# A change to a kernel

A Trainium2 kernel in Tile. Each change is traced through the code before it is run; then its result is given, and at the end why.

## The inputs

From the reference program:

~~~python
D_MODEL = 1024
BATCH = 1
SEQ = 512
DEPTH = 1
GRID_W = 64
D_MIX = 256
N_BRANCH = 4
EPS = 1e-6
HY_ORDER = 2
HY_SHORT = 3
HY_BANDS = 16
HY_EMB = 2 * HY_BANDS + 1
HY_FFN = 64
HY_TARGET = 1e-2
HY_FAST_DECAY = 0.3
HY_SLOW_DECAY = 1.5
FN_GROUPS = 4
MLA_HEADS = 4
MLA_NOPE = 64
MLA_ROPE = 32
MLA_V = 64
MLA_Q_RANK = 256
MLA_KV_RANK = 128
ROPE_THETA = 10000.0
Q_BLOCK = 128
NA_HEADS = 4
NA_HEAD_DIM = D_MIX // NA_HEADS
NA_WIN_R = 8
NA_WIN_C = 16
N_EXPERTS = 16
EC_CAPACITY_FACTOR = 2
D_FF_EXPERT = 1024
PLE_DIM = 256
HY_COLS = 3 * D_MIX
FN_COLS = D_MIX
NA_COLS = 3 * D_MIX
GATE_COLS = N_BRANCH * D_MODEL
IN_SIZES = (HY_COLS, FN_COLS, MLA_Q_RANK, MLA_KV_RANK, MLA_ROPE, NA_COLS, GATE_COLS)
IN_COLS = sum(IN_SIZES)
kernel_name = "hybrid_hyena_fnet_mla_natten_ec_moe_encoder"
~~~

The reference program's inputs, by name, type and shape:

~~~text
x: float32 [1, 512, 1024]
p: float32 [1, 1, 512, 256]
norm1_g: float32 [1, 1024]
w_in: float32 [1, 1024, 6304]
b_gate: float32 [1, 4096]
hy_conv_w: float32 [1, 3, 768]
hy_conv_b: float32 [1, 768]
hf_w1: float32 [1, 33, 64]
hf_b1: float32 [1, 64]
hf_freq: float32 [1, 2, 64]
hf_w2: float32 [1, 64, 64]
hf_b2: float32 [1, 64]
hf_w3: float32 [1, 64, 1024]
hy_skip: float32 [1, 2, 256]
q_norm_g: float32 [1, 256]
w_uq: float32 [1, 256, 384]
kv_norm_g: float32 [1, 128]
w_ukv: float32 [1, 128, 512]
rpb: float32 [1, 4, 15, 31]
w_br: float32 [1, 4, 256, 1024]
w_out: float32 [1, 1024, 1024]
norm2_g: float32 [1, 1024]
w_router: float32 [1, 1024, 16]
w_e_gate: float32 [1, 16, 1024, 1024]
w_e_up: float32 [1, 16, 1024, 1024]
w_e_down: float32 [1, 16, 1024, 1024]
norm3_g: float32 [1, 1024]
w_ple_gate: float32 [1, 1024, 1024]
w_ple_proj: float32 [1, 256, 1024]
final_g: float32 [1024]
~~~

## The kernel

This version passes the check below. Parts that the changes do not touch are left out, as marked.

~~~python
import math
from contextlib import ExitStack, contextmanager, nullcontext
import numpy as np
import concourse.bass as bass
from concourse import mybir
F32 = mybir.dt.float32
F32R = mybir.dt.float32r
I32 = mybir.dt.int32
U32 = mybir.dt.uint32
AF = mybir.ActivationFunctionType
ALU = mybir.AluOpType
AX = mybir.AxisListType
PSUM = bass.MemoryType.PSUM
DRAM = bass.MemoryType.DRAM
D = 1024
T = 512
R, C = 8, 64
EPS = 1e-6
NEG = -1.0e30
TWO_PI_1 = 6.28125
TWO_PI_2 = float(np.float32(2 * math.pi - 6.28125))
TWO_PI_3 = float(np.float32(2 * math.pi - 6.28125 - float(np.float32(2 * math.pi - 6.28125))))
MAGIC = 12582912.0
PI_CLAMP = 3.1415925
TP = np.arange(T)
NAT = (TP % R) * C + TP // R
PAR = np.array([r * C + 2 * c2 + par for par in range(2) for c2 in range(32) for r in range(8)])
BIG = 14
HEAP = 26
MB = 11
NP = 14
LP = 100
FN = (2, 4)
XW = (1, 5, 7)
PW = (3,)
KS = 4
WARM = 4
SOLO = (14, 15)
AGAIN = {(1, 0): "y", (2, 3): "y", (2, 4): "m", (2, 5): "m"}
N_ALL = 14 * 12 - 9
TAIL = (5, 6, 7, 8, 9, 10, 11, 12) + (0, 1, 2, 3) + (13, 4, 5, 6) + (7,) + (8, 9, 10, 11, 12, 13, 4, 5) + (6, 8, 9, 10) + (11,)
HOLD = 4
SOON = 3
FAR = 4096.0
SM = {}
def _smalls_layout():
    off = 0
    for name, n in (("g1", 8), ("bg", 32), ("cw0", 6), ("cw1", 6), ("cw2", 6), ("cb", 6), ("sk", 4), ("qg", 2),
                    ("kg", 1), ("g3", 8), ("g2", 8), ("fr0", 1), ("fr1", 1), ("fb1", 1), ("fb2", 1)):
        SM[name] = (off, n)
        off += n
    return off
NSM = _smalls_layout()
def shape_constants():
    f = np.arange(256)
    c = {}
    tok = PAR.reshape(4, 128)
    ang = 2 * np.pi * (f[None, None, :] + 0.5) * tok[:, :, None] / 1024.0
    c["c_ht"] = np.concatenate([np.cos(ang), np.sin(ang)], axis=2)
    fi = f.reshape(2, 128)
    ai = 2 * np.pi * (fi[:, :, None] + 0.5) * PAR[None, None, :] / 1024.0
    c["c_hi"] = np.stack([np.cos(ai), np.sin(ai)], axis=2) / 512.0
    fo = np.array([r * C + cc for cc in range(C) for r in range(4)])
    af = 2 * np.pi * ((fo[None, None, :] * tok[:, :, None]) % 512) / 512.0
    c["c_ft"] = np.concatenate([np.cos(af), np.sin(af)], axis=2)
    a64 = 2 * np.pi * np.outer(np.arange(64), np.arange(64)) / 64.0
    sc = 1.0 / math.sqrt(512 * 64)
    cc64 = np.zeros((128, 256))
    for g in range(2):
        s = slice(64 * g, 64 * g + 64)
        cc64[s, 64 * g:64 * g + 64] = np.cos(a64) * sc
        cc64[s, 128 + 64 * g:128 + 64 * g + 64] = -np.sin(a64) * sc
    c["c_c64"] = cc64
    f32 = np.float32
    inv = (f32(10000.0) ** (-np.arange(0, 32, 2, dtype=f32) / f32(32))).astype(f32)
    ra = (np.arange(T, dtype=f32)[:, None] * inv).astype(f32)[NAT].T.astype(np.float64)
    co = np.concatenate([np.cos(ra), np.cos(ra)])
    si = np.concatenate([-np.sin(ra), np.sin(ra)])
    c["c_rope"] = np.stack([np.tile(co, (4, 1)), np.tile(si, (4, 1))], axis=1)
    t01 = np.linspace(0.0, 1.0, T, dtype=f32)
    bands = np.linspace(1e-4, 15, 16, dtype=f32)
    za = ((f32(2.0 * math.pi) * np.arange(T, dtype=f32))[:, None] * bands).astype(f32) / f32(T)
    z = np.concatenate([t01[:, None], np.cos(za.astype(np.float64)), -np.sin(za.astype(np.float64))], axis=1)
    c["c_z"] = z[PAR].T
    mx, mn = math.log(1e-2) / 0.3, math.log(1e-2) / 1.5
    dl = np.abs(np.linspace(mn, mx, 256, dtype=f32))
    win = np.exp(-(t01[:, None] * dl).astype(np.float64))
    wb = win.copy()
    wb[0] = 0.0
    c["c_win"] = np.stack([win, wb], axis=1)[PAR].reshape(4, 128, 512).transpose(1, 0, 2)
    q = np.arange(128)
    cl, rq = q // 8, q % 8
    masks = []
    for typ, c0, k0, nk in ((0, 0, 0, 24), (1, 16, 8, 32), (2, 48, 40, 24)):
        cq = c0 + cl
        cs = np.clip(cq - 8, 0, 48)
        ck = k0 + np.arange(nk)
        ok = (ck[None, :] >= cs[:, None]) & (ck[None, :] < cs[:, None] + 16)
        masks.append(np.repeat(np.where(ok, 0.0, NEG), 8, axis=1))
    c["c_mask"] = np.concatenate(masks, axis=1)
    c["c_id"] = np.eye(128)
    c["c_rev"] = np.kron(np.eye(2), np.eye(64)[::-1])
    c["c_nat"] = np.tile(NAT[None, :], (128, 1))
    return {k: np.ascontiguousarray(v, dtype=np.float32) for k, v in c.items()}
def layouts(inp):
    a = {k: np.asarray(v) for k, v in inp.items()}
    x = a["x"][0]
    o = {"x": x}
    o["xT"] = x[NAT].T.reshape(8, 128, T).transpose(1, 0, 2)
    w = a["w_in"][0]
    cols = list(range(0, 768)) + list(range(768, 1024)) + list(range(1024, 1280)) + list(range(1280, 1408))
    pe = np.arange(1408, 1440)
    sw = np.concatenate([pe[16:], pe[:16]])
    cols += list(pe) + list(sw) + list(pe) + list(sw)
    cols += list(range(1440, 2208)) + list(range(2208, 6304))
    wt = w[:, cols].reshape(8, 128, 50, 128).transpose(2, 1, 0, 3).reshape(50, 128, 1024)
    o["w_in"] = wt
    o["w_br"] = a["w_br"][0].reshape(4, 2, 128, 8, 128).transpose(0, 3, 2, 1, 4).reshape(32, 128, 256)
    wuq = a["w_uq"][0].reshape(256, 4, 96)
    nope = wuq[:, :, :64].reshape(256, 256)
    pe = wuq[:, :, 64:]
    pes = np.concatenate([pe[:, :, 16:], pe[:, :, :16]], axis=2)
    wq = np.concatenate([nope, pe.reshape(256, 128), pes.reshape(256, 128)], axis=1)
    o["w_uq"] = wq.reshape(2, 128, 512).transpose(1, 0, 2)
    wkv = a["w_ukv"][0].reshape(128, 4, 128)
    o["w_ukv"] = np.concatenate([wkv[:, :, :64].reshape(128, 256), wkv[:, :, 64:].reshape(128, 256)], axis=1)
    rp = a["rpb"][0]
    pad = np.zeros((4, 15 * 31 + 128), np.float32)
    pad[:, 64:64 + 465] = rp.reshape(4, 465)
    q = np.arange(128)
    cl, rq = q // 8, q % 8
    m, rk = np.arange(32), np.arange(8)
    idx = 64 + (rk[None, None, :] - rq[:, None, None] + 7) * 31 + (m[None, :, None] + 7 - cl[:, None, None])
    o["rpb"] = pad[:, idx].transpose(1, 0, 2, 3).reshape(128, 4, 256)
    o["w_out"] = a["w_out"][0].reshape(4, 2, 128, 2, 512).transpose(3, 0, 2, 1, 4).reshape(8, 128, 1024)
    sm = np.zeros((128, NSM), np.float32)
    def put(name, v):
        off, n = SM[name]
        v = np.asarray(v).reshape(n, -1).T
        sm[:v.shape[0], off:off + n] = v
    put("g1", a["norm1_g"][0])
# ... lines 142 to 162 left out
    gate, up = (a[k][0].reshape(16, 8, 128, 1024) for k in ("w_e_gate", "w_e_up"))
    o["w_gu"] = np.concatenate([gate, up], axis=3)
    o["w_dn"] = a["w_e_down"][0].reshape(16, 4, 2, 128, 1024).transpose(0, 1, 3, 2, 4).reshape(16, 4, 128, 2048)
    o["w_ple_gate"] = a["w_ple_gate"][0].reshape(8, 128, 1024)
# ... lines 167 to 171 left out
def in_order(tc, nc, mark, engine):
    last, on = None, False
    for i in list(nc.cur_bb.bb.instructions):
        if on and i.engine == engine:
            if last is not None:
                tc.add_manual_dep(i, last.name, mybir.DependencyInfo(
                    mybir.DependencyClass.NoSync, mybir.DependencyReason.DATA), reason="in order")
            last = i
        on = on or i is mark
def body(tc, nc, A, out):
    with ExitStack() as ctx:
        _body(ctx, tc, nc, A, out)
def _body(ctx, tc, nc, A, out):
    act, dve, pool, pe, sp = nc.scalar, nc.vector, nc.gpsimd, nc.tensor, nc.sync
    p0 = ctx.enter_context(tc.tile_pool(name="p0", bufs=1))
    dram = ctx.enter_context(tc.tile_pool(name="dram", bufs=1, space=DRAM))
    psum = ctx.enter_context(tc.tile_pool(name="psum", bufs=1, space=PSUM))
    NBANK = {"mm": 2, "pj": 1, "y": 1, "b": 2, "t": 2}
    def ps(tag):
        return psum.tile([128, 512], F32, name=f"ps_{tag}", tag=tag, bufs=NBANK[tag])
    sm = p0.tile([128, NSM], F32, name="sm")
    act.dma_start(sm, A["sm"])
    ident = p0.tile([128, 128], F32, name="ident")
    ones = p0.tile([128, 1], F32, name="ones")
    dve.memset(ones, 1.0)
    rfil = p0.tile([128, 4], F32, name="rfil")
    tiny = ctx.enter_context(tc.tile_pool(name="tiny", bufs=1))
    rbs = p0.tile([128, 512], F32, name="rbs")
    def S(name, i=0):
        o, n = SM[name]
        return sm[:, o + i:o + i + 1]
# ... lines 203 to 207 left out
    hbg = p0.tile([128, 32], F32, name="hbg")
    dve.tensor_scalar(hbg, sm[:, SM["bg"][0]:SM["bg"][0] + 32], 0.5, None, op0=ALU.mult)
    def small(n, tag, dt=F32, bufs=8):
        return tiny.tile([128, 16], dt, name=tag, tag=tag, bufs=bufs)[:, :n]
    def rows(ap, b):
        return bass.AP(tensor=ap.tensor, offset=ap.offset + b * 16 * D, ap=[[D, 16], [C * D, 8], [1, D]])
    def rstd(v, scale, out=None, tag="r", part=None):
        n = v.shape[1]
        ve = small(n, tag + "v", bufs=2)
        if part is None:
            dve.tensor_scalar(ve, v, scale, EPS, op0=ALU.mult, op1=ALU.add)
        else:
            dve.scalar_tensor_tensor(ve, v, scale, part, op0=ALU.mult, op1=ALU.add)
        i = small(n, tag + "i", I32, bufs=2)
# ... lines 222 to 227 left out
        for it in range(3):
            if n == 1:
                dve.scalar_tensor_tensor(t, y, ve, y, op0=ALU.mult, op1=ALU.mult)
            else:
                dve.tensor_mul(t, y, y)
                dve.scalar_tensor_tensor(t, t, -0.5, ve, op0=ALU.mult, op1=ALU.mult)
            y2 = y if it < 2 else out if out is not None else small(n, tag + "o", bufs=2)
            dve.scalar_tensor_tensor(y2, t, 1.5, y, op0=ALU.add, op1=ALU.mult)
            y = y2
        return y
    def row_bcast(r, tag="b"):
        p = ps(tag)
        for b in range(4):
            pe.matmul(p[:, b * 128:(b + 1) * 128], r[:, b:b + 1].to_broadcast([128, 128]), ident,
                      start=True, stop=True)
        return p
    ring = ctx.enter_context(tc.tile_pool(name="ring", bufs=3))
    mpool = ctx.enter_context(tc.tile_pool(name="mp", bufs=1))
    def MT(name, dt=F32):
        return mpool.tile([128, 512], dt, name=name, tag="m", bufs=MB)
    def YT(name, dt=F32R):
        return mpool.tile([128, 512], dt, name=name, tag="y", bufs=8)
    ctxL = ctx.enter_context(ExitStack())
    ctxR = ctx.enter_context(ExitStack())
    hpool = ctxL.enter_context(tc.tile_pool(name="hT", bufs=1))
    wsp = ctxL.enter_context(tc.tile_pool(name="wsplit", bufs=2))
    gp = ctxL.enter_context(tc.tile_pool(name="gp", bufs=1))
    rb = ctxL.enter_context(tc.tile_pool(name="rb", bufs=4))
    ctxB = ctxR.enter_context(ExitStack())
    pin = ctxB.enter_context(tc.tile_pool(name="pin", bufs=8, side="right"))
    heap = ctxB.enter_context(tc.tile_pool(name="heap", bufs=HEAP, side="right"))
    def H(name, dt=F32):
        return heap.tile([128, 512], dt, name=name, tag="h")
    def PIN(name):
        return pin.tile([128, 512], F32, name=name, tag="p")
    def U_():
        return gp.tile([128, 528], F32, name="U", tag="U", bufs=2)
    wq = {}
    spare = []
    def room():
        if not spare:
            t = ring.tile([128, 2048], F32, name="w", tag="w")
            spare.extend([t[:, 0:1024], t[:, 1024:2048]])
        return spare.pop(0)
    def wload(key, src):
        t = room()
        sp.dma_start(t, src)
        wq[key] = t
    def wsplit(key):
        raw = wq.pop(key)
        hi = wsp.tile([128, 1024], F32R, name="whi", tag="whi")
        act.copy(hi, raw)
        lo = wsp.tile([128, 1024], F32R, name="wlo", tag="wlo")
        (pool if key in PW else dve).tensor_sub(lo, raw, hi.bitcast(F32))
        return hi, lo
    def split(name, v, alloc=H, eng=dve):
        n, w = v.shape
        hi = (YT if name == "ht" else alloc)(name + "h", F32R)[0:n, 0:w]
        lo = (YT if name == "P" else MT if name == "M" else alloc)(name + "l", F32R)[0:n, 0:w]
        act.copy(hi, v)
        eng.tensor_sub(lo, v, hi.bitcast(F32))
        return hi, lo
    def mms(p, w, ws, m, ms, start, stop):
        mm3(p, w[0][:, ws], w[1][:, ws], m[0][:, ms], m[1][:, ms], start, stop)
# ... lines 292 to 297 left out
    hhi = [hpool.tile([128, 512], F32R, name=f"hhi{k}") for k in range(8)]
    hlo = [hpool.tile([128, 512], F32R, name=f"hlo{k}") for k in range(8)]
    xt_ = []
    for k in range(8):
        t = PIN("xk")
        sp.dma_start(t, A["xT"][:, k])
        if k in XW:
            wload(XW.index(k), A["w_in"][XW.index(k)])
# ... lines 306 to 315 left out
    for k in range(8):
        s2 = H("sq")
        act.activation(s2, xt_[k], AF.Square)
        if sq is None:
            sq = s2
        else:
            dve.tensor_add(sq, sq, s2)
    w3 = [H("w3a"), H("w3b")]
    for o in range(2):
        sp.dma_start(w3[o][0:64], A["hf_w3"][:, o * 512:(o + 1) * 512])
    win = []
    for i in range(4):
        t = YT("win", F32)
        sp.dma_start(t, A["c_win"][:, i])
        win.append(t)
    ht = []
    for i in range(4):
        t = H("ht")
        sp.dma_start(t, A["c_ht"][i])
        ht.append(t)
    for m in range(3, 6):
# ... lines 337 to 341 left out
    def sin_layer(p, fr, fb):
        a = H("sa")[0:64]
        dve.tensor_scalar(a, p, S(fb)[0:64], S(fr)[0:64], op0=ALU.add, op1=ALU.mult)
        k = H("sk")[0:64]
        dve.tensor_scalar(k, a, 1.0 / (2 * math.pi), MAGIC, op0=ALU.mult, op1=ALU.add)
        dve.tensor_scalar(k, k, MAGIC, None, op0=ALU.subtract)
        for c in (TWO_PI_1, TWO_PI_2, TWO_PI_3):
            dve.scalar_tensor_tensor(a, k, -c, a, op0=ALU.mult, op1=ALU.add)
        dve.tensor_scalar(a, a, PI_CLAMP, -PI_CLAMP, op0=ALU.min, op1=ALU.max)
        act.activation(a, a, AF.Sin)
        return a
    def mm3(p, whi, wlo, mhi, mlo, start, stop):
        pe.matmul(p, whi, mhi, start=start, stop=False)
        pe.matmul(p, whi, mlo, start=False, stop=False)
        pe.matmul(p, wlo, mhi, start=False, stop=stop)
    def proj(whi, wlo, tag="mm"):
        p = ps(tag)
        for k in range(8):
            s = slice(k * 128, (k + 1) * 128)
            mm3(p, whi[:, s], wlo[:, s], hhi[k], hlo[k], k == 0, k == 7)
        return p
    def proj_in(m, dst, view=None):
        p = proj(*(w01[m] if m < 3 else wsplit(m)), "pj" if m == 2 else "mm")
        if view is None:
            dve.tensor_mul(dst, p, rbs)
        else:
            dve.tensor_mul(view(dst), p.rearrange("p (c a r) -> p a c r", a=2, r=8),
                           rbs.rearrange("p (c a r) -> p a c r", a=2, r=8))
    UC = []
    for m in range(6):
        U = U_()
# ... lines 373 to 391 left out
        if m == FN[1]:
            p = ps("b")
            pe.matmul(p[0:64], w1[0:64, 64:128], h1, start=True, stop=True)
            h2 = split("h2", sin_layer(p[0:64], "fr1", "fb2"))
            w3 = [split("w3", w3[o][0:64]) for o in range(2)]
    ht = [split("ht", t) for t in ht]
    Pt, Mt = [], []
    prs = ps("t")
    for i in range(4):
        fb = []
        for o in range(2):
            p = ps("b")
            mms(p, h2, slice(i * 128, (i + 1) * 128), w3[o], slice(0, 512), True, True)
            f = H("fb")
            dve.tensor_mul(f, p, win[i])
            fb.append(f)
        P_, M_, Q_ = H("P"), H("M"), H("Q")
# ... lines 409 to 422 left out
    KR, KI = [], []
# ... lines 424 to 440 left out
    for fc in range(2):
        r = []
        for tab in range(2):
            t = H("hi")
            sp.dma_start(t, A["c_hi"][fc, :, tab])
            r.append(t)
        hi_t.append(r)
# ... lines 448 to 506 left out
    Y = {}
    @contextmanager
    def later(n):
        c = tc.cur_priority
        tc.cur_priority = c + n
        yield
        if n:
            tc.cur_priority = c
    def put_y(n, c, t):
        hi = YT("yh")
        act.copy(hi, t)
        lo = YT("yl")
        dve.tensor_sub(lo, t, hi.bitcast(F32))
        Y[n, c] = hi, lo
# ... lines 521 to 534 left out
    M = [MT(f"M{d}") for d in range(8)]
    first = [True] * 8
    def gates(n):
        wbr = []
        for d in range(8):
            wload(("g", n, d), A["w_in"][18 + n * 8 + d])
            t = rb.tile([128, 256], F32, name="wb", tag="wb")
            sp.dma_start(t, A["w_br"][n * 8 + d])
            wbr.append(t)
        for d in range(8):
            bh = rb.tile([128, 256], F32R, name="bh", tag="bh", bufs=2)
            act.copy(bh, wbr[d])
            bl = rb.tile([128, 256], F32R, name="bl", tag="bl", bufs=2)
            dve.tensor_sub(bl, wbr[d], bh.bitcast(F32))
            p = proj(*wsplit(("g", n, d)))
            g = gp.tile([128, 512], F32, name="sg", tag="sg", bufs=3)
# ... lines 551 to 556 left out
            if first[d]:
                dve.scalar_tensor_tensor(M[d], g, 1.0, q, op0=ALU.add, op1=ALU.mult)
                first[d] = False
            else:
                dve.scalar_tensor_tensor(g, g, 1.0, q, op0=ALU.add, op1=ALU.mult)
                dve.tensor_add(M[d], M[d], g)
# ... lines 563 to 565 left out
    for i in range(2):
        sp.dma_start(rpb[i].rearrange("p (h m) -> p h m", h=2), A["rpb"][:, 2 * i:2 * i + 2])
    mk = [H("mk0"), H("mk1")]
    sp.dma_start(mk[0][:, 0:448], A["c_mask"][:, 0:448])
    sp.dma_start(mk[1][:, 0:192], A["c_mask"][:, 448:640])
    BM = {}
    for typ, (m0, nk, mt, mo) in enumerate(((64, 192, 0, 0), (0, 256, 0, 192), (0, 192, 1, 0))):
        for pair in range(2):
            t = H("BM")
# ... lines 575 to 599 left out
    KB = ((0, 24, 0), (8, 32, 1), (24, 32, 1), (40, 24, 2))
    PIECES = (((0, 64, 0, 0), (64, 192, 1, 0)), ((0, 128, 1, 0), (128, 256, 2, 0)),
              ((0, 128, 2, 0), (128, 256, 3, 0)), ((0, 128, 3, 0), (128, 192, 0, 64)))
    for pair in range(2):
        py = ps("y")
        for b in range(4):
# ... lines 606 to 630 left out
            PTt = H("PTn")
            for i, (a0, a1, vc, ro) in enumerate(PIECES[b]):
                n = a1 - a0
                for hh in range(2):
                    o = i * 256 + hh * 128
                    pe.transpose(pt[0:ro + n, o:o + 128], sv[:, hh, a0 - ro:a1], ident)
                act.copy(PTt[ro:ro + n, i * 256:(i + 1) * 256], pt[ro:ro + n, i * 256:(i + 1) * 256])
            for i, (a0, a1, vc, ro) in enumerate(PIECES[b]):
                n = a1 - a0
                for hh in range(2):
# ... lines 641 to 649 left out
    for i in range(2):
        t = H("rope")
        sp.dma_start(t, A["c_rope"][:, i])
        rope.append(t)
    wuq = []
    for k in range(2):
        t = H("wuq")
        sp.dma_start(t, A["w_uq"][:, k])
        wuq.append(split("wuq", t))
    wukv = H("wukv")
    sp.dma_start(wukv, A["w_ukv"])
    wukv = split("wukv", wukv)
    cs_, sq_ = [], []
# ... lines 663 to 699 left out
    for m in range(4):
# ... lines 701 to 703 left out
        if m < 2:
            act.copy(qT[2 * m][0:64], p[0:64])
            act.copy(qT[2 * m + 1][0:64], p[64:128])
        else:
            t = H("qpe")
            dve.tensor_mul(t, p, rope[m - 2])
# ... lines 710 to 718 left out
    V = [H("V0"), H("V1")]
# ... lines 720 to 726 left out
    for pair in range(2):
        PT = {}
# ... lines 729 to 764 left out
    for i in range(4):
        t = H("ft")
        sp.dma_start(t, A["c_ft"][i])
        ft.append(split("ft", t))
    c64 = H("c64")
    sp.dma_start(c64[:, 0:256], A["c_c64"])
    c64 = split("c64", c64[:, 0:256])
    ut = []
# ... lines 773 to 808 left out
    xr = ctx.enter_context(tc.tile_pool(name="xr", bufs=1, side="right", reuse_waits="tile"))
    X = [xr.tile([128, D], F32, name=f"X{b}") for b in range(4)]
    nat = xr.tile([128, T], F32, name="nat")
    ia = xr.tile([128, 32], F32, name="ia")
    iap = xr.tile([128, 8], F32, name="iap")
    iai = xr.tile([128, 9], I32, name="iai")
    wr = xr.tile([128, 8, 16], F32, name="wr")
    soon = ctx.enter_context(tc.tile_pool(name="soon", bufs=SOON, side="right", reuse_waits="tile"))
    wo = ctxR.enter_context(tc.tile_pool(name="wo", bufs=8, side="right", reuse_waits="tile"))
    def load_out(half):
        r_ = []
        for kp in range(4):
            wload("o", A["w_out"][half * 4 + kp])
            raw = wq.pop("o")
            for kk in range(2):
                r = raw[:, kk * 512:(kk + 1) * 512]
                hi = wo.tile([128, 512], F32R, name="woh", tag="woh")
                act.copy(hi, r)
                lo = wo.tile([128, 512], F32R, name="wol", tag="wol")
# ... lines 828 to 832 left out
    for b in range(4):
        sp.dma_start(X[b], rows(A["x"], b))
    wout = [load_out(0)]
    ctxL.close()
    xl = ctx.enter_context(tc.tile_pool(name="xl", bufs=1, reuse_waits="tile"))
    def XH(name, dt=F32):
        return xl.tile([128, 512], dt, name=name, tag="x", bufs=8)
    xT = [[XH("xT"), XH("xT")] for b in range(4)]
    xe = xl.tile([128, D], F32, name="xe")
    grow = xl.tile([128, D], F32, name="grow")
    same = xl.tile([128, 64], F32, name="same")
    one = xl.tile([128, 128], F32, name="one")
    e6 = [xl.tile([128, 64], F32, name=f"e6{i}") for i in range(2)]
    wgp = ctx.enter_context(tc.tile_pool(name="wgp", bufs=4, reuse_waits="tile"))
    zp = ctx.enter_context(tc.tile_pool(name="zp", bufs=4, reuse_waits="tile"))
    h2d = dram.tile([T, D], F32, name="h2d")
    def ZT(name):
        return zp.tile([128, D], F32, name=name, tag="z")
    pT = ZT("pT")
    wpp = [ZT("wpp") for k in range(2)]
    def bcast_row(t, ap):
        act.dma_start(t, bass.AP(tensor=ap.tensor, offset=ap.offset, ap=[[0, 128], [1, D]]))
    MG = []
# ... lines 856 to 871 left out
    lgw = [xl.tile([128, 64], F32, name=f"lgw{i}") for i in range(2)]
    for i in range(2):
        dve.memset(lgw[i], 0.0)
    h2 = [rbs, MT("h2")]
    def last_rows(h):
        s = slice(h * 512, (h + 1) * 512)
        dve.scalar_tensor_tensor(h2[h], X[3][:, s], r2[:, 3:4], grow[:, s], op0=ALU.mult, op1=ALU.mult)
        act.dma_start(rows(h2d[:], 3)[:, :, s], h2[h])
    ss = small(8, "ss", bufs=1)
    r2 = small(4, "r2", bufs=1)
    lgp = ps("y")
    aTp = ps("pj")
    def sumsq(t, acc, junk):
        act.activation(junk, t, AF.Square, accum_out=acc)
# ... lines 886 to 930 left out
    big = ctx.enter_context(tc.tile_pool(name="big", bufs=BIG // 2 - SOON, side="right", reuse_waits="tile"))
# ... lines 932 to 969 left out
    for b in range(3):
        hb = ZT("h2")
        dve.scalar_tensor_tensor(hb, X[b], r2[:, b:b + 1], grow, op0=ALU.mult, op1=ALU.mult)
        act.dma_start(rows(h2d[:], b), hb)
    with tc.issue_after(last.ins):
        last_rows(1)
    num, numi = small(16, "num", bufs=1), small(16, "numi", I32, bufs=1)
    dst = [num[:, i:i + 1] for i in range(2)]
    dsti = [numi[:, i:i + 1] for i in range(2)]
    tok, far, xi = num[:, 3:5], num[:, 5:7], [numi[:, 2 + b:3 + b] for b in range(2)]
    act.dma_start(tok, bass.AP(tensor=A["c_nat"].tensor, offset=A["c_nat"].offset + 256, ap=[[1, 128], [128, 2]]))
    for i, e in enumerate(SOLO):
        dve.tensor_scalar(dst[i], ia[:, e:e + 1], 2.0, None, op0=ALU.mult)
        dve.tensor_scalar(dst[i][64:128], dst[i][64:128], 1.0, None, op0=ALU.add)
    dve.tensor_copy(dsti[1], dst[1])
    def parts(hi, lo, v):
        act.copy(hi, v)
        dve.tensor_sub(lo, v, hi.bitcast(F32))
    def xpart(b, i):
        p = ps("t")
        for k in range(4):
            pe.transpose(p[:, k * 128:(k + 1) * 128], X[b][:, (4 * i + k) * 128:(4 * i + k + 1) * 128], ident)
        xps[b, i] = MT("xTh", F32R), YT("xTl")
        parts(*xps[b, i], p)
    nsplit, ahead = 0, []
    def gsplit(k, h):
        nonlocal nsplit
        if nsplit < 2:
            gh_.append((MT if nsplit else XH)("gh", F32R))
            gl_.append((MT if nsplit else XH)("gl", F32R))
        hi, lo = gh_[nsplit % 2], gl_[nsplit % 2]
        nsplit += 1
        v = WG[k][:, h * 512:(h + 1) * 512]
        i = act.activation(hi, v, AF.Copy, scale=S("g3", k))
        dve.scalar_tensor_tensor(lo, v, S("g3", k), hi.bitcast(F32), op0=ALU.mult, op1=ALU.subtract)
        return hi, lo, i
    xps, Z, zb, WG = {}, [], {}, []
    def base(i, k0, k1):
        bp, h = divmod(i, 2)
        if k0 == 0:
            zb[i] = [ps("b"), ps("b")]
            if h == 0:
                z = place()
                Z.extend([z[:, 0:1024], z[:, 1024:2048]])
        for k in range(k0, k1):
            gh, gl = (ahead.pop(0) if ahead else gsplit(k, h))[:2]
            for j in range(2):
                hi, lo = xps[2 * bp + j, k // 4]
                t = slice((k % 4) * 128, (k % 4 + 1) * 128)
                mm3(zb[i][j], hi[:, t], lo[:, t], gh, gl, k == 0, k == 7)
        if k1 == 8:
            for j in range(2):
                act.copy(Z[2 * bp + j][:, h * 512:(h + 1) * 512], zb[i][j])
    gh_, gl_ = [], []
    n_w = 0
    def place():
        nonlocal n_w
        n_w += 1
        pos = (n_w - 1) % 14 if n_w <= N_ALL else TAIL[n_w - N_ALL - 1]
        if pos < 4:
            return wgp.tile([128, 2048], F32, name="w3", tag="w3")
        if pos < 7:
            return ring.tile([128, 2048], F32, name="w", tag="w")
        if pos < 7 + SOON:
            return soon.tile([128, 2048], F32, name="w4", tag="w4")
        return big.tile([128, 2048], F32, name="w2", tag="w2")
    def wtile(src):
        t = place()
        sp.dma_start(t, src)
        return t[:, 0:1024], t[:, 1024:2048]
    ys = [MT("ys"), MT("ys")]
    sg = XH("sg")
    hd = XH("hd").rearrange("p (a b c) -> p a b c", a=4, b=2)
    def fetch(j):
        return pool.indirect_dma_start(out=xe, out_offset=None, in_=h2d[:],
                                       in_offset=bass.IndirectOffsetOnAxis(ap=iai[:, j:j + 1], axis=0))
    def fetch_first(par):
        pool.indirect_dma_start(out=xe[0:64], out_offset=None, in_=h2d[:],
                                in_offset=bass.IndirectOffsetOnAxis(ap=iai[0:64, 8 * par:8 * par + 1], axis=0))
    def turn_first():
        p = ps("t")
        for k in range(8):
            pe.transpose(p[:, k * 64:(k + 1) * 64], xe[0:64, k * 128:(k + 1) * 128], ident[0:64, 0:64])
        t = XH("xt")
        act.copy(t[:, 0:256], p[:, 0:256])
        dve.tensor_copy(t[:, 256:512], p[:, 256:512])
        return t
    def turn(j):
        r_ = []
        for i in range(2):
            p = ps("t")
            for k in range(4):
                c = slice((4 * i + k) * 128, (4 * i + k + 1) * 128)
                pe.transpose(p[:, k * 128:(k + 1) * 128], xe[:, c], ident)
            t = XH("xt")
            act.copy(t, p)
            r_.append(t)
        return r_
    def halves(t):
        return [t[:, 0:512], t[:, 512:1024]]
    def early(k):
        if k < 2:
            return [XH("we"), XH("we")]
        if k < 4:
            return [YT("we", F32), YT("we", F32)]
        return [MT("we"), MT("we")]
    early_, first_ = [], []
    def load(e):
        wg, wu, wd = [], [], []
        for k in range(8):
            if (e, k) in AGAIN:
                T_ = YT if AGAIN[e, k] == "y" else MT
                for i, w in enumerate((wg, wu)):
                    w.append([T_("we", F32) for h in range(2)])
                    for h in range(2):
                        c = i * 1024 + h * 512
                        early_.append(sp.dma_start(w[k][h], A["w_gu"][e, k, :, c:c + 512]))
            elif (e, k) == (1, 7):
                for i, w, t in zip(range(2), (wg, wu), (grow, ZT("we"))):
                    w.append(halves(t))
                    with tc.issue_after(first_[-1].ins):
                        early_.append(sp.dma_start(t, A["w_gu"][e, k, :, i * 1024:(i + 1) * 1024]))
            else:
                with tc.issue_after(early_[-1].ins) if e == 2 and k > 5 or e == 3 else nullcontext():
                    for w, t in zip((wg, wu), wtile(A["w_gu"][e, k])):
                        w.append(halves(t))
        if e == 14:
            for i in range(4):
                t = place().rearrange("p (k d) -> p k d", k=2)
                sp.dma_start(t, A["w_ple_gate"][2 * i:2 * i + 2].rearrange("k p d -> p k d"))
                WG.extend([t[:, 0], t[:, 1]])
        for k in range(8):
            if e == 0:
                wd.append(early(k))
                for h in range(2):
                    c = (k % 2) * 1024 + h * 512
                    d = sp.dma_start(wd[k][h], A["w_dn"][e, k // 2, :, c:c + 512])
                    if k == 7:
                        first_.append(d)
            elif k % 2 == 0:
                with tc.issue_after(early_[-1].ins) if e < 3 else nullcontext():
                    wd.extend(halves(w) for w in wtile(A["w_dn"][e, k // 2]))
        return wg, wu, wd
    def up_part(e, xts, w2, acc, k0, k1):
        for k in range(k0, k1):
            if e < 2:
                x = xts[e][:, k * 64:(k + 1) * 64]
            else:
                x = xts[k // 4][:, (k % 4) * 128 + (e % 2) * 64:(k % 4) * 128 + (e % 2 + 1) * 64]
            for t, w in zip(acc, w2):
                for h in range(2):
                    pe.matmul(t[h * 64:(h + 1) * 64], x, w[k][h], start=k == 0, stop=k == 7)
    def gated(acc):
        act.activation(sg, acc[0], AF.Silu)
        dve.tensor_mul(sg, sg, acc[1])
    def up(e, xts):
        wg, wu, wd = load(e)
        acc = ps("mm"), ps("mm")
        up_part(e, xts, (wg, wu), acc, 0, 8)
        gated(acc)
        return wd
    def paired(y, lt, w, k0=0, k1=8, order=range(8)):
        for n, k in list(enumerate(order))[k0:k1]:
            for h in range(2):
                pe.matmul(y[h * 64:(h + 1) * 64], lt[:, k % 4, k // 4, :], w[k][h],
                          start=n == 0, stop=n == 7)
    def hidden():
        p = ps("t")
        for k in range(4):
            pe.transpose(p[:, k * 128:(k + 1) * 128], sg[:, k * 128:(k + 1) * 128], ident)
        act.copy(hd.rearrange("p a b c -> p (a b c)"), p)
    def down(e, wd):
        y = ps("y")
        paired(y, hd, wd)
        if e >= NP:
            return y
        r = slice((e % 2) * 64, (e % 2 + 1) * 64)
        for h in range(2):
            hs = slice(h * 64, (h + 1) * 64)
            act.activation(ys[h][r], y[hs], AF.Copy, scale=ia[hs, 16 + e:17 + e])
    def scatter(s_, hi, lo, add):
        for b in range(4):
            for h in range(2):
                p = ps(("b", "pj", "b", "y")[(2 * b + h) % 4])
                t = s_[:, b * 128:(b + 1) * 128]
                pe.matmul(p, t, hi[h], start=True, stop=False)
                pe.matmul(p, t, lo[h], start=False, stop=True)
                s = slice(h * 512, (h + 1) * 512)
                dve.tensor_add(add[b][:, s], add[b][:, s], p)
    def spread(j):
        sel = MT("sel", F32R)
        dve.tensor_scalar(sel, nat, iap[:, j:j + 1], None, op0=ALU.is_equal)
        yh, yl = [[MT("yh", F32R) for h in range(2)] for i in range(2)]
        for h in range(2):
            parts(yh[h], yl[h], ys[h])
        scatter(sel, yh, yl, X)
    def half(t, q, h):
        if h:
            dve.tensor_scalar(t, q, 0.5, None, op0=ALU.mult)
        else:
            act.activation(t, q, AF.Copy, scale=0.5)
    def project(blocks):
        for b in blocks:
            for h in range(2):
                q = ps(("pj", "y")[h])
                for k in range(2):
                    pe.matmul(q, pT[:, k * 512 + b * 128:k * 512 + (b + 1) * 128],
                              wpp[k][:, h * 512:(h + 1) * 512], start=k == 0, stop=k == 1)
                half(pp[b][h], q, 0)
    def project_rows():
        pg = XH("pg")
        pool.indirect_dma_start(out=pg[:, 0:256], out_offset=None, in_=A["p"],
                                in_offset=bass.IndirectOffsetOnAxis(ap=iai[:, 7:8], axis=0))
        p = ps("t")
        for k in range(2):
            pe.transpose(p[:, k * 128:(k + 1) * 128], pg[:, k * 128:(k + 1) * 128], ident)
        act.copy(pg[:, 256:512], p[:, 0:256])
        for i in range(2):
            q = ps("b")
            for k in range(2):
                t = slice(256 + k * 128 + i * 64, 256 + k * 128 + (i + 1) * 64)
                for h in range(2):
                    pe.matmul(q[h * 64:(h + 1) * 64], pg[:, t], wpp[k][:, h * 512:(h + 1) * 512],
                              start=k == 0, stop=k == 1)
            half(ppg[i], q, i)
    def embed():
        for i in range(2):
            r = slice(i * 64, (i + 1) * 64)
            with tc.issue_after(cast.ins):
                for j in range(2):
                    dve.tensor_copy(one[r, j * 64:(j + 1) * 64], ident[r, r])
        p = ps("t")
        for i, e in enumerate(SOLO):
            v = p[:, i * 64:(i + 1) * 64]
            pe.matmul(v, ia[0:64, e:e + 1].to_broadcast([64, 128]), ident[0:64, 0:64], start=True, stop=True)
            dve.tensor_scalar(e6[i], v, iap[:, 6:7], None, op0=ALU.is_equal)
        dve.tensor_scalar(same, p[:, 64:128], ia[:, 14:15], None, op0=ALU.is_equal)
        dup = num[:, 2:3]
        dve.reduce_sum(dup, same, axis=AX.X)
        dve.scalar_tensor_tensor(dst[0], dup, FAR, dst[0], op0=ALU.mult, op1=ALU.add)
        dve.tensor_copy(dsti[0], dst[0])
    def gather():
        s1, sT = MT("s1"), MT("sT", F32R)
        dve.tensor_scalar(s1, nat, iap[:, 7:8], None, op0=ALU.is_equal)
        p = ps("t")
        for b in range(4):
            pe.transpose(p[:, b * 128:(b + 1) * 128], s1[:, b * 128:(b + 1) * 128], ident)
        act.copy(sT, p)
        for b in range(2, 4):
            dve.reduce_sum(far[:, b - 2:b - 1], sT[:, b * 128:(b + 1) * 128].bitcast(F32), axis=AX.X)
        dve.scalar_tensor_tensor(far, far, FAR, tok, op0=ALU.mult, op1=ALU.add)
        for b in range(2):
            dve.tensor_copy(xi[b], far[:, b:b + 1])
        q = [ps("b"), ps("b")]
        for b in range(4):
            t = sT[:, b * 128:(b + 1) * 128]
            for h in range(2):
                hi, lo = MT("xh", F32R), MT("xl", F32R)
                parts(hi, lo, X[b][:, h * 512:(h + 1) * 512])
                pe.matmul(q[h], t, hi, start=b == 0, stop=False)
                pe.matmul(q[h], t, lo, start=False, stop=b == 3)
        for i in range(2):
            for h in range(2):
                (dve.tensor_copy if h else act.copy)(xg[i][h * 64:(h + 1) * 64], q[h][i * 64:(i + 1) * 64])
    def spread_rows(m, y, t):
        q = ps("b")
        for h in range(2):
            pe.matmul(q[h * 64:(h + 1) * 64], m[h], y[h], start=True, stop=True)
        dve.tensor_add(t, t, q)
    def row_sums(v, tag, junk):
        a = small(2, tag + "a", bufs=2)
        for i in range(2):
            s = slice(i * 256, (i + 1) * 256)
            sumsq(v[:, s], a[:, i:i + 1], junk[:, s])
        return a
    def row_rstd(a, tag):
        q = ps("t")
        for i in range(2):
            pe.matmul(q[:, 0:1], one, a[:, i:i + 1], start=i == 0, stop=i == 1)
        return rstd(q[:, 0:1], 1.0 / D, tag=tag)
    g3 = sm[:, SM["g3"][0]:SM["g3"][0] + 8].rearrange("p (b a c) -> p a b c", b=2, c=1)
    def finish_start(x_, xgT, junk):
        for i in range(2):
            p = ps("t")
            s = slice(i * 256, (i + 1) * 256)
            for k in range(2 * i, 2 * i + 2):
                pe.transpose(p[:, k * 128:(k + 1) * 128], x_[:, k * 128:(k + 1) * 128], ident)
            dve.tensor_mul(*(v[:, s].rearrange("p (a b c) -> p a b c", a=2, b=2) for v in (xgT, p)),
                           g3[:, 2 * i:2 * i + 2].to_broadcast([128, 2, 2, 64]))
        return row_sums(x_, "u", junk)
    def finish_factor(a):
        r = row_rstd(a, "u")
        dve.tensor_scalar(r, r, 0.5, None, op0=ALU.mult)
        return r
    def finish_gate(c, xgT, k0, k1):
        paired(c, xgT.rearrange("p (a b c) -> p a b c", a=4, b=2), [halves(w) for w in WG], k0, k1,
               (0, 4, 1, 5, 2, 6, 3, 7))
    def finish_gated(i, x_, c, r, zg, junk):
        for s in (slice(0, 256), slice(256, 512)):
            act.activation(zg[:, s], c[:, s], AF.Tanh, scale=r)
            dve.scalar_tensor_tensor(zg[:, s], zg[:, s], 1.0, ppg[i][:, s], op0=ALU.add, op1=ALU.mult)
            dve.tensor_add(x_[:, s], x_[:, s], zg[:, s])
        a = row_sums(x_, "w", junk)
        dve.tensor_mul(x_, x_, fin)
        return a
    def finish_end(x_, a):
        dve.tensor_scalar(x_, x_, row_rstd(a, "w"), None, op0=ALU.mult)
    pp = [None] * 4
    with later(LP), tc.issue_after(merge.ins):
        idle = ps("b")
        for i in range(HOLD):
            pe.matmul(idle, h2[0][:, 0:128], h2[0], start=True, stop=True)
    fetch_first(0)
    xts = [turn_first()]
    fetch_first(1)
    mark = nc.cur_bb.bb.instructions[-1]
    for e in range(NP):
        wd = up(e, xts)
        if e % 2 == 0 and e:
            spread(e // 2 - 1)
        if e == 0:
            xts.append(turn_first())
        if e in (2, 3, 4, 5):
            pp[e - 2] = [YT("PP", F32) for i in range(2)] if e < 4 else halves(grow if e < 5 else ZT("pp3"))
            project((e - 2,))
        if e == 1:
            ppg = [rbs, MT("ppg")]
            project_rows()
        if e == 10:
            with tc.issue_after(g.ins):
                embed()
        if e == 12:
            xg = [MT("xg") for i in range(2)]
            gather()
        hidden()
        if e % 2:
            nxt = turn(e // 2 + 1)
        else:
            g = fetch(e // 2 + 1)
        down(e, wd)
        if e % 2:
            xts = nxt
    wg, wu, wd = load(14)
    acc = ps("mm"), ps("mm")
    up_part(14, xts, (wg, wu), acc, 0, 2)
    spread(6)
    for i in range(2):
        spread_rows([e6[i], e6[i]], ys, xg[i])
    for b in range(2):
        xpart(b, 0)
    up_part(14, xts, (wg, wu), acc, 2, 8)
    ahead.extend(gsplit(k, 0) for k in range(2))
    with tc.issue_after(ahead[1][2].ins):
        gated(acc)
    for b in range(2):
        xpart(b, 1)
    base(0, 0, 4)
    hidden()
    base(0, 4, 8)
    y = down(14, wd)
    y14, xgT = xe[:, 0:512], xe[:, 512:1024]
    act.activation(y14, y, AF.Copy, scale=ia[:, 30:31])
    dve.tensor_add(xg[0], xg[0], y14)
    fin = MT("fin")
    for h in range(2):
        hs = slice(h * 64, (h + 1) * 64)
        pool.dma_start(fin[hs], bass.AP(tensor=A["gfb"].tensor, offset=A["gfb"].offset + h * 512, ap=[[0, 64], [1, 512]]))
    gfb = [XH("gfb") for h in range(2)]
    for h in range(2):
        pool.dma_start(gfb[h], bass.AP(tensor=A["gfb"].tensor, offset=A["gfb"].offset + h * 512, ap=[[0, 128], [1, 512]]))
    base(1, 0, 8)
    spread_rows([same[0:64], same[64:128]], [y14[0:64], y14[64:128]], xg[1])
    a14 = finish_start(xg[0], xgT, y14)
    for b in range(2, 4):
        xpart(b, 0)
    wd = up(15, xts)
    r14 = finish_factor(a14)
    for b in range(2, 4):
        xpart(b, 1)
    base(2, 0, 4)
    hidden()
    base(2, 4, 8)
    y = down(15, wd)
    xgT2, zg2 = XH("xgT"), XH("zg")
    for i in range(2):
        s = slice(i * 256, (i + 1) * 256)
        dve.scalar_tensor_tensor(xg[1][:, s], y[:, s], ia[:, 31:32], xg[1][:, s], op0=ALU.mult, op1=ALU.add)
    c14 = ps("pj")
    finish_gate(c14, xgT, 0, 8)
    a15 = finish_start(xg[1], xgT2, zg2)
    a14 = finish_gated(0, xg[0], c14, r14, y14, xgT)
    base(3, 0, 4)
    r15 = finish_factor(a15)
    finish_end(xg[0], a14)
    base(3, 4, 8)
    c15 = ps("mm")
    finish_gate(c15, xgT2, 0, 8)
    finish_end(xg[1], finish_gated(1, xg[1], c15, r15, zg2, xgT2))
    in_order(tc, nc, mark, pe.engine)
    stores = []
    def store(to, at, v, most):
        i = pool.indirect_dma_start(out=to, out_offset=bass.IndirectOffsetOnAxis(ap=at, axis=0), in_=v,
                                    in_offset=None, bounds_check=most, oob_is_err=False)
        for j in stores:
            tc.declare_no_dep(i.ins, j.ins, reason="the stores' rows are disjoint")
        stores.append(i)
    s3 = small(8, "s3", bufs=1)
    for b in range(4):
        for h in range(2):
            s = slice(h * 512, (h + 1) * 512)
            sumsq(X[b][:, s], s3[:, b * 2 + h:b * 2 + h + 1], nat)
    s3b = small(4, "s3b", bufs=1)
    dve.reduce_sum(s3b, s3.rearrange("p (b h) -> p b h", h=2), axis=AX.X)
    r3 = small(4, "r3", bufs=1)
    dve.tensor_scalar(r3, rstd(s3b, 1.0 / D), 0.5, None, op0=ALU.mult)
    for b in range(4):
        s4 = small(2, "s4", bufs=2)
# ... lines 1387 to 1399 left out
        if b < 2:
            sp.dma_start(rows(out, b), X[b])
        else:
            store(out, xi[b - 2], X[b], T - 1)
    for i in range(2):
        store(out.rearrange("t (h d) -> (t h) d", h=2), dsti[i], xg[i], 2 * T - 1)
_OUT = "out_0_dram"
def kernel(**inputs):
# ... lines 1408 to 1412 left out
    for name, v in layouts(inputs).items():
        key = f"in_{name}_dram"
        arrays[key] = v
        aps[name] = nc.dram_tensor(key, v.shape, mybir.dt.from_np(v.dtype), kind="ExternalInput").ap()
    out = nc.dram_tensor(_OUT, (T, D), F32, kind="ExternalOutput").ap()
    with _tile.TileContext(nc) as tc:
        body(tc, nc, aps, out)
    r = _run(nc, [arrays], core_ids=[0])
    return r.results[0][_OUT].reshape(1, T, D)
~~~

## The check

Each version is built for the chip and then run in the instruction-level simulator with its race detector on. The run must end, and the outputs must be finite and agree with the reference within bounds. A version can fail by a data race, a semaphore race, a deadlock, NaN or inf, wrong values, a read of memory that it has not written, or a refusal by the build. The simulator fills memory that was never written with NaN and refuses most reads of bytes that still belong to an earlier tile. Tile gives a tile its slot at its first write; tiles of one tag take their slots in the order in which the code first writes them, while other ready work may be reordered; a deadlock over slots is found when the kernel is built.

## Change 1, to the kernel above

~~~diff
--- before.py
+++ after.py
@@ -37,8 +37,8 @@
 WARM = 4
 SOLO = (14, 15)
 AGAIN = {(1, 0): "y", (2, 3): "y", (2, 4): "m", (2, 5): "m"}
-N_ALL = 14 * 12 - 9
-TAIL = (5, 6, 7, 8, 9, 10, 11, 12) + (0, 1, 2, 3) + (13, 4, 5, 6) + (7,) + (8, 9, 10, 11, 12, 13, 4, 5) + (6, 8, 9, 10) + (11,)
+N_ALL = 14 * 12 - 10
+TAIL = (4, 5, 6, 7, 8, 9, 10, 11) + (12, 13, 0, 1) + (2, 3, 4, 5) + (6,) + (7, 8, 9, 10, 11, 2, 3, 4) + (5, 7, 8, 9) + (10,)
 HOLD = 4
 SOON = 3
 FAR = 4096.0
@@ -1084,11 +1084,17 @@
                     for h in range(2):
                         c = i * 1024 + h * 512
                         early_.append(sp.dma_start(w[k][h], A["w_gu"][e, k, :, c:c + 512]))
+            elif (e, k) == (0, 7):
+                wg.append(ys)
+                wu.append(h2)
             elif (e, k) == (1, 7):
                 for i, w, t in zip(range(2), (wg, wu), (grow, ZT("we"))):
                     w.append(halves(t))
                     with tc.issue_after(first_[-1].ins):
                         early_.append(sp.dma_start(t, A["w_gu"][e, k, :, i * 1024:(i + 1) * 1024]))
+                for i, t in enumerate(ys + h2):
+                    with tc.issue_after(early_[-1].ins):
+                        early_.append(sp.dma_start(t, A["w_gu"][0, 7, :, i * 512:(i + 1) * 512]))
             else:
                 with tc.issue_after(early_[-1].ins) if e == 2 and k > 5 or e == 3 else nullcontext():
                     for w, t in zip((wg, wu), wtile(A["w_gu"][e, k])):
~~~

### Trace

1. The diff, hunk by hunk.
 - Constants: `N_ALL` goes from 159 to 158. `TAIL` is renumbered, which touches pool tags `w3`, `w`, `w4`, `w2` through `place()`.
 - `load`, new branch `(0, 7)`: `wg.append(ys)` and `wu.append(h2)`. There is no DMA and no `wtile`. The buffers are two `ys` tiles (tag `m`), `rbs` and the `MT("h2")` tile.
 - `load`, branch `(1, 7)`: four added `sp.dma_start` calls write 512-column pieces of `w_gu[0, 7]` into `ys[0]`, `ys[1]`, `h2[0]`, `h2[1]`, each under an `issue_after` edge.

2. Does the count of `place()` calls still match `N_ALL`? For experts 0 to 13 the full count is 14 × 12 = 168. Expert 0 takes none of 4 down tiles, `AGAIN` removes 4, `(1, 7)` removes 1, and now `(0, 7)` removes 1. That gives 158, which matches.

3. Does `TAIL` continue the cycle? 158 mod 14 = 4, and `TAIL` now starts at 4. Its lengths 8 + 4 + 4 + 1 + 8 + 4 + 1 = 30 cover the w_gu of 14, the four WG tiles, the down tiles of 14, one Z, the w_gu of 15, its down tiles and the last Z. WG sits at 12, 13, 0, 1, and later entries 2 to 11 name none of these. Z sits at 6, and the entries after it (7–11, 2–4, 5, 7–9, 10) do not name 6. The second Z at 10 follows `up(15)` in the code, whose matmuls read the earlier position 10. The renumbering is consistent.

4. Are shapes and indices right for the new operands? `up_part` uses `w[k][h]` with h in 0, 1. For k = 7, `wg[7]` is `ys`, two [128, 512] F32 tiles, and `wu[7]` is `h2`, likewise. Pieces i = 0, 1 read gate columns 0–1023 and pieces 2, 3 read up columns 1024–2047, because `w_gu` joins gate and up on axis 3. The matmul operands are SBUF F32, the same form as the other weights. Legality closes.

5. Who writes `ys` before its first read? The first loop trip is e = 0: `wd = up(e, xts)`. Inside it, `wg, wu, wd = load(e)` runs `load(0)`, which only appends the names at k = 7. Then `up_part(e, xts, (wg, wu), acc, 0, 8)` runs k = 0 to 7 and at k = 7 issues `pe.matmul(t[h * 64:(h + 1) * 64], x, w[k][h], ...)` with `w[7][h]` being `ys[0]`, `ys[1]`. The four new DMAs are in `load(1)`, reached by `up(1, xts)` on the second trip. `ys` is created by `ys = [MT("ys"), MT("ys")]`, and every line from there to the loop is printed. None writes it. The first write in code order is `act.activation(ys[h][r], ...)` in `down(0, wd)`, which is also after the matmul.

6. Can `issue_after` pull the DMA ahead of that read? The edge is from an earlier `early_` DMA to the new one; it only delays it. Dependencies follow the traced order, so the matmul of expert 0 is the earlier accessor and the DMA is a write after a read. No printed line reverses this. The tile is therefore read with no write before it: it has no slot of its own at that point, and whatever bytes it names are unwritten or left by another `m` tile.

7. What does the `h2` half of the operand hold? `h2[0]` is `rbs` and `h2[1]` is written by `last_rows`, read there by `act.dma_start(rows(h2d[:], 3)[:, :, s], h2[h])`. Those bytes are written and finite, but at e = 0 they are normalised rows of block 3, not up-weights. `acc[1]` would be wrong even without step 5.

8. Is there later damage? `down(0)` writes `ys[h][0:64]`. `load(1)` then overwrites all 128 rows of both `ys` tiles with weights, and `down(1)` restores only rows 64 to 127. `spread(0)`, called at e = 2, would scatter weights in place of expert 0's output. That is a second value fault, met after step 5.

9. Weighing: the slot renumbering and counts close. The certain fault on every schedule is the k = 7 matmul of expert 0 reading `ys` before any write, because the fill was put in the next expert's load. The stale `h2` operand and the clobbered `ys` rows rank below it, since they give wrong finite values later. The forecast is a failure as a read of memory never written, with a build refusal over the unplaced tile as the less likely form.

Verdict before the run: it reads memory that it has not written, or goes out of bounds (chance of passing: 2 in 100).

### Result

The version read memory that it had not written, or went out of bounds.

~~~text
RuntimeError: Attempt to read data for sbuf tensor ys_4694 (id: 858) accessed memory that's potentially conflicting with
  - Ml_4155 (line 247, 
~~~

## Trying a fix

Step 5 found it: `ys_4694` is the `ys` that expert 0's k = 7 matmul reads unwritten; `Ml_4155` is another `m` tile at those bytes; the message is cut after line 247. The fill belongs in `load(0)`, which also cures steps 7 and 8.

~~~diff
--- before.py
+++ after.py
@@ -1088,4 +1088,6 @@
                 wg.append(ys)
                 wu.append(h2)
+                for i, t in enumerate(ys + h2):
+                    sp.dma_start(t, A["w_gu"][e, k, :, i * 512:(i + 1) * 512])
             elif (e, k) == (1, 7):
                 for i, w, t in zip(range(2), (wg, wu), (grow, ZT("we"))):
@@ -1093,7 +1095,4 @@
                     with tc.issue_after(first_[-1].ins):
                         early_.append(sp.dma_start(t, A["w_gu"][e, k, :, i * 1024:(i + 1) * 1024]))
-                for i, t in enumerate(ys + h2):
-                    with tc.issue_after(early_[-1].ins):
-                        early_.append(sp.dma_start(t, A["w_gu"][0, 7, :, i * 512:(i + 1) * 512]))
             else:
                 with tc.issue_after(early_[-1].ins) if e == 2 and k > 5 or e == 3 else nullcontext():
~~~

Each piece is now written before expert 0's matmul reads it, and `down` overwrites `ys` only afterwards. The `h2` fills wait for the row stores and idle matmuls. The tight count is tag `m`: two `ys`, one `h2` and eight early down tiles make exactly `MB` = 11. Their earlier users precede the loop, so the slots should come free; a left-out `m` tile that lives longer could deadlock the build. Chance of passing: 85 in 100.

The patched version passed the check.

The run confirms that filling `ys` and `h2` inside `load(0)` removes the refused read, and that the eleven "m" slots suffice; it was not run on a chip. The patch cures the fault and keeps the saving of one `place()` call. It gives up the fills' `issue_after` edges: they are now traced ahead of expert 0's down loads. The cures claimed for steps 7 and 8 follow from the code; no run tested them alone.

## Why change 1 failed

The deciding rule, that most reads of bytes that still belong to an earlier tile are refused, comes from the check's statement and the message. Before the change, `load(0)` took k = 7 through `wtile`, which traces the `sp.dma_start` before it returns the views, so the matmul's read always had its write in front. By the code a chip would be harmed too (not run): expert 0 would multiply by foreign bytes.

The trace in hindsight. The forecast before the first run was right, and step 5 decided it. Recounted: 168 − 4 − 4 − 1 − 1 = 158, 158 mod 14 = 4, and `TAIL` has 30 entries, so steps 2 and 3 hold. Step 7 rests partly on left-out lines: only the call `last_rows(1)` is printed, so the contents given for `h2[0]` are likely, not shown. The result settles step 6's doubt about whose bytes are read: a tile of tag "m". The second faults, the stale `h2` and the overwritten `ys` rows, never showed in a run. The patched version has neither: its fills are traced before the matmuls of `up(0)`, hence before `down(0)` writes `ys`.

To carry over. When a weight piece is moved into borrowed tiles, check that the DMA filling them is traced before the matmul that reads them, and before the tile's later owner writes it; a fill placed in the next expert's load comes after both where that load is traced only after this expert's `down`, as for `ys` here.
